# A change to a kernel

A Trainium2 kernel in raw Bass. Each change is traced through the code before it is run; then its result is given, and at the end why.

## The inputs

From the reference program:

~~~python
D_MODEL = 1024
BATCH = 1
SEQ = 256
DEPTH = 2
D_MIX = D_MODEL
DIFF_WIDTH = D_MIX // 2
DSA_WIDTH = D_MIX - DIFF_WIDTH
DIFF_HEADS = 4
DIFF_V_DIM = DIFF_WIDTH // DIFF_HEADS
DIFF_QK_DIM = DIFF_V_DIM // 2
DSA_HEADS = 4
DSA_HEAD_DIM = DSA_WIDTH // DSA_HEADS
IDX_HEADS = 8
IDX_DIM = 64
INDEX_TOPK = 256
ROPE_THETA = 500000.0
ROPE_FRACTION = 4
Q_BLOCK = 128
NORM_EPS = 1e-6
SUBLN_EPS = 1e-5
LN_EPS = 1e-6
SPLIT_SIZES = (
    DIFF_WIDTH, DIFF_WIDTH, DIFF_WIDTH, DIFF_WIDTH,
    DSA_WIDTH, DSA_WIDTH, DSA_WIDTH, DSA_WIDTH,
    IDX_HEADS * IDX_DIM, IDX_DIM, IDX_HEADS,
)
N_IN = sum(SPLIT_SIZES)
SPLIT_OFFSETS = [int(o) for o in np.cumsum(SPLIT_SIZES)[:-1]]
kernel_name = 'hybrid_diffattn_dsa_parallel_heads'
_drawn_inputs = setup_inputs
def setup_inputs(seed: int = 0) -> dict:
    key = jax.random.key(seed)
    ks = jax.random.split(key, 14)
    nrm = jax.random.normal
    f32 = jnp.float32
    return {
        'x': nrm(ks[0], (BATCH, SEQ, D_MODEL), f32),
        'positions': jnp.arange(SEQ, dtype=jnp.int32),
        'pre_norm_w': 1.0 + 0.02 * nrm(ks[1], (DEPTH, D_MODEL), f32),
        'post_norm_w': 1.0 + 0.02 * nrm(ks[2], (DEPTH, D_MODEL), f32),
        'w_in': nrm(ks[3], (DEPTH, D_MODEL, N_IN), f32) * D_MODEL ** -0.5,
        'w_out': nrm(ks[4], (DEPTH, D_MIX, D_MODEL), f32) * D_MIX ** -0.5,
        'lambda_q1': 0.1 * nrm(ks[5], (DEPTH, DIFF_QK_DIM), f32),
        'lambda_k1': 0.1 * nrm(ks[6], (DEPTH, DIFF_QK_DIM), f32),
        'lambda_q2': 0.1 * nrm(ks[7], (DEPTH, DIFF_QK_DIM), f32),
        'lambda_k2': 0.1 * nrm(ks[8], (DEPTH, DIFF_QK_DIM), f32),
        'diff_subln_w': 1.0 + 0.02 * nrm(ks[9], (DEPTH, DIFF_V_DIM), f32),
        'idx_k_norm_w': 1.0 + 0.02 * nrm(ks[10], (DEPTH, IDX_DIM), f32),
        'idx_k_norm_b': 0.02 * nrm(ks[11], (DEPTH, IDX_DIM), f32),
    }
def setup_inputs(seed=0):
    import zlib
    import numpy as np
    out = dict(_drawn_inputs(seed))
    spreads = {}
    factors = {}
    for name, (base, spread) in spreads.items():
        noise = np.random.default_rng([zlib.crc32(name.encode()), seed]).standard_normal(out[name].shape)
        drawn = base * np.exp(spread * noise) if base else spread * noise
        out[name] = __import__('jax').numpy.asarray(drawn.astype(out[name].dtype))
    for name, factor in factors.items():
        out[name] = (out[name] * factor).astype(out[name].dtype)
    return out
~~~

## The kernel

This version passes the check below. Parts that the changes do not touch are left out, as marked.

~~~python
from contextlib import ExitStack
import numpy as np
import concourse.bass as bass
from concourse import mybir
F32 = mybir.dt.float32
F32R = mybir.dt.float32r
I32 = mybir.dt.int32
ALU = mybir.AluOpType
ACT = mybir.ActivationFunctionType
AX = mybir.AxisListType
P = 128
DEPTH = 2
SEQ = 256
D_MODEL = 1024
WIDTH = 512
HEADS = 4
E = WIDTH // HEADS
DIFF_QK = E // 2
IDX_HEADS = 8
IDX_DIM = WIDTH // IDX_HEADS
N_IN = 9 * WIDTH + IDX_DIM + IDX_HEADS
TOPK = min(256, SEQ // 4)
ROPE_THETA = 500000.0
ROPE_FRACTION = 4
NORM_EPS, SUBLN_EPS, LN_EPS = 1e-6, 1e-5, 1e-6
BLOCKS = SEQ // P
KT = D_MODEL // P
FIRST_TILES = 2
SINGLE = 4
SPLIT = WIDTH // 2
CUTS = (slice(0, WIDTH), slice(WIDTH, D_MODEL))
LAST_CUTS = (slice(0, WIDTH), slice(WIDTH, WIDTH + SPLIT), slice(WIDTH + SPLIT, D_MODEL))
WARM_UP = 7
HALF = KT // 2
FREQ_AT = DEPTH * KT + DEPTH + BLOCKS
NEG = -1e30
TAKEN = -3e38
TAKEN_ABOVE = -2e38
IQ, MIXED, DG, SG, DQ, DK, SQ, SK, DV, SV = range(10)
PARTS = (8, 9, 3, 7, 0, 1, 4, 5, 2, 6)
TAIL_N = IDX_DIM + IDX_HEADS
CUT = (TAIL_N + WIDTH) // 2
WIDTHS = [CUT if c in (MIXED, DG) else WIDTH for c in range(10)]
CHUNKS = len(WIDTHS)
assert sum(WIDTHS) == N_IN
IN_UNITS = 2 * CHUNKS
UNITS = IN_UNITS + 4
GROUPS = BLOCKS * CHUNKS
RING = 4
assert UNITS % RING == 0
REST = [(c, b) for c in range(2, CHUNKS) for b in range(BLOCKS)]
def order(layer):
    return ([(0, 0), (0, 1), (1, 0), (1, 1)] if layer == 0 else [(0, 0), (1, 0), (0, 1), (1, 1)]) + REST
def place(layer, chunk, b):
    return order(layer).index((chunk, b))
HD = DIFF_QK // ROPE_FRACTION // 2
HS = E // ROPE_FRACTION // 2
NF = HD + HS
PRE_N = FREQ_AT + NF
XT_N = PRE_N + KT * SEQ
ROW = dict(lq1=DIFF_QK, lk1=DIFF_QK, lq2=DIFF_QK, lk2=DIFF_QK, ik_w=IDX_DIM, ik_b=IDX_DIM,
           post=D_MODEL, lam_init=1, one_minus=1)
AT = {}
for _name, _n in ROW.items():
    AT[_name] = (sum(ROW[x] for x in AT), sum(ROW[x] for x in AT) + _n)
ROW_N = sum(ROW.values())
T_IK, T_DK, T_PD0, T_PD1A, T_SK, T_PD1B = 4, 5, 7, 8, 9, 11
T_MD0, T_MD1, T_MS0, T_MS1 = 12, 13, 14, 15
T_USES = 16
PS0, PS1 = range(3, 5)
LANES = 32
SQUARES = P // LANES
S_IDX, S_DIFF0, S_DIFF1, S_DSA0, S_DSA1 = 0, 6, 8, 12, 13
S_USES = 15
SCORES_IN_O = (2, 3, 8, 9)
SCORES_IN_S = tuple(j for j in range(S_USES) if j not in SCORES_IN_O)
class Count:
    def __init__(self, sem, per_layer, before=0):
        self.sem, self.per_layer, self.before = sem, per_layer, before
    def at(self, layer, n):
        return layer * self.per_layer + (self.before + n)
def build_trunk(nc, x, x_t, rows, w_in, w_out, scratch, out):
    ctx = ExitStack()
    with ctx:
        def sb(name, shape, dt=F32):
            return ctx.enter_context(nc.sbuf_tensor(name, shape, dt))
        def pb(name, shape, dt=F32):
            return ctx.enter_context(nc.psum_tensor(name, shape, dt))
        def sem(name):
            return ctx.enter_context(nc.semaphore(name))
        def count(name, per_layer, before=0):
            return Count(sem(name), per_layer, before)
# ... lines 93 to 96 left out
        h_lo = sb("h_lo", [P, KT, SEQ], F32R)
        m_hi = sb("m_hi", [P, HALF, SEQ], F32R)
        m_lo = sb("m_lo", [P, HALF, SEQ], F32R)
        xres = sb("xres", [P, BLOCKS, D_MODEL])
        gate = sb("gate", [P, BLOCKS, 2, WIDTH])
# ... lines 102 to 107 left out
        ikT = sb("ikT", [P, SEQ])
        dqT = sb("dqT", [P, BLOCKS, HEADS, P])
        dkT = sb("dkT", [P, HEADS, SEQ])
        sqT = sb("sqT", [P, BLOCKS, HEADS, P])
        skT = iqT[:, :, :, :].rearrange("p b f t -> p (b f t)").rearrange("p (f s) -> p f s", f=HEADS)
        xt = sb("xt_pbuf", [P, XT_N])
        pbuf = xt[:, PRE_N:XT_N].rearrange("p (a n) -> p a n", n=WIDTH)
        pT = sb("pT", [P, 3, WIDTH])
        mixn = sb("mixn", [P, 2, WIDTH])
        work = [sb("work0", [P, P]), sb("work1", [P, SEQ])]
        top8 = sb("top8", [P, 8])
# ... lines 119 to 126 left out
        neg_half = st[:, 0:8]
        ms_x, rx, ry = st[:, 8:10], st[:, 10:12], st[:, 14:16]
        ms_o, ro = st[:, 16:24], st[:, 24:32]
        ep = st[:, 32:48]
        lam_s, lam_e, neg_lam = st[:, 48:50], st[:, 50:52], st[:, 52:53]
        ik_st, ik_mv, ik_r, ik_e = st[:, 56:68], st[:, 68:72], st[:, 72:74], st[:, 74:76]
        spare = st[:, 76:77]
        iw = st[:, 80:96]
        neg_max = st[:, 96:112]
        sums = st[:, 112:128]
        inv = st[:, 128:144]
        sum_sq = st[:, 144:152]
        subln = st[:, 152:153]
        rd, rs = st[:, 154:156], st[:, 156:158]
        squares = mixn[:, :, :].rearrange("p b n -> p (b n)")
        prob_buf = {PS0: dkT[:, 0:2, :].rearrange("p f t -> p (f t)"), PS1: dqT[:, :, :, :].rearrange("p b f t -> p (b f t)")}
        A = [pb("bank_a0", [P, WIDTH]), pb("bank_a1", [P, WIDTH])]
        S = [pb("bank_s0", [P, WIDTH]), pb("bank_s1", [P, WIDTH])]
        T = [pb("bank_t0", [P, WIDTH]), pb("bank_t1", [P, WIDTH])]
        O = [pb("bank_o0", [P, WIDTH]), pb("bank_o1", [P, WIDTH])]
        def score_bank(j):
            return O[j % 2] if j in SCORES_IN_O else S[j % 2]
        Y = [A, S]
        raw_landed = [count(f"raw_landed{i}", 16 * (UNITS // RING)) for i in range(RING)]
        hi_done = count("hi_done", UNITS)
        lo_done = count("lo_done", UNITS)
        corner_landed = [sem(f"corner_landed{c}") for c in range(2)]
        corner_hi = [sem(f"corner_hi{c}") for c in range(2)]
        corner_lo = sem("corner_lo")
        tile_landed = {k: sem(f"tile_landed{k}") for k in range(1, SINGLE - 1)}
        tile_hi, tile_lo = sem("tile_hi"), sem("tile_lo")
# ... lines 158 to 171 left out
        out_landed = sem("out_landed")
        t_filled = count("t_filled", T_USES, -T_IK)
        t_drained = count("t_drained", T_USES, -T_IK)
        s_filled = count("s_filled", S_USES)
        s_freed = count("s_freed", S_USES)
# ... lines 177 to 185 left out
        ro_ready = count("ro_ready", 2)
        ik_var = count("ik_var", 1)
        ik_rstd = count("ik_rstd", 1)
        ik_ready = count("ik_ready", 1)
        h_hi_done = count("h_hi_done", 4, -4)
        h_lo_done = count("h_lo_done", 4, -4)
        rope_done = count("rope_done", 5)
        iq_filled, iq_copied = sem("iq_filled"), sem("iq_copied")
        iq_squares, iq_landed = sem("iq_squares"), sem("iq_landed")
        dq_squares, sq_squares = count("dq_squares", 1), count("sq_squares", 1)
        iq_put = sem("iq_put")
        dq_put, sq_put = count("dq_put", 16 * SQUARES), count("sq_put", 16 * SQUARES)
        dq_landed, sq_landed = count("dq_landed", 16), count("sq_landed", 16)
        rq_ready = count("rq_ready", BLOCKS)
        prob_squares = count("prob_squares", 2)
        prob_put = {n: count(f"prob_put{n}", 16 * SQUARES) for n in range(PS0, PS1 + 1)}
        prob_landed = {n: count(f"prob_landed{n}", 16) for n in range(PS0, PS1 + 1)}
        subln_ready = count("subln_ready", 1)
        combined = count("combined", 3)
        mixn_ready = count("mixn_ready", 4, 2)
        lam_summed = count("lam_summed", 1)
        lam_exped = count("lam_exped", 1)
        y_split = sem("y_split")
        ident_ready = sem("ident_ready")
        neg_half_ready = sem("neg_half_ready")
        causal_ready = sem("causal_ready")
        angles_ready = sem("angles_ready")
        trig_ready = sem("trig_ready")
        pool_chain = count("pool_chain", POOL_STEPS)
        dve_chain = count("dve_chain", DVE_STEPS)
        pool_setup = sem("pool_setup")
        ends = (S[1], T[0])
        last_ms = st[:, 153:154]
        def chunk_width(u):
            return WIDTHS[u // 2] if u < IN_UNITS else WIDTH
        def unit(ring, u):
            return ring[:, u % RING, :, 0:chunk_width(u)]
        def weights(layer, u):
            if u < IN_UNITS:
                width = WIDTHS[u // 2]
                k0, c0, w = u % 2 * HALF * P, sum(WIDTHS[:u // 2]), w_in
            else:
                width = WIDTH
                k0, c0, w = (u - IN_UNITS) // 2 * HALF * P, (u - IN_UNITS) % 2 * WIDTH, w_out
            return w[layer, k0:k0 + HALF * P, c0:c0 + width].rearrange("(k p) n -> p k n", p=P)
        def param(name):
            a, b = AT[name]
            return prm[:, a:b]
        def bank_of(layer, g):
            if layer == 0 and g in (2, 3):
                return S[g - 2]
            if layer == 0 and g in (4, 5):
                return O[g - 4]
            return A[g % 2]
# ... lines 240 to 242 left out
        def x_at(k):
            return PRE_N + k * SEQ
        def tile(ring, k):
            return ring[:, 0, k:k + 1, :]
        def corner(ring, c):
            return ring[:, 0, 0, c * SPLIT:(c + 1) * SPLIT]
        def piece(ring, u, i):
            return ring[:, u, FIRST_TILES * i:FIRST_TILES * (i + 1), :]
        y_w = pbuf[:, :, :].rearrange("p (b a) n -> p b (a n)", b=BLOCKS)
        ik_tmp = pbuf[:, 1, 0:2 * BLOCKS * 2 * HD].rearrange("p (t b d) -> p t b d", t=2, b=BLOCKS)
        block = ctx.enter_context(nc.Block())
        @block.sync
        def _(sp):
            cuts = [0, x_at(1)] + [x_at(FIRST_TILES * q) for q in range(1, 4)] + [XT_N]
            def put(n, buf, written):
                for i in range(SQUARES):
                    to = scratch[n].rearrange("(j r) a (i c) -> i r a j c", j=SQUARES, i=SQUARES)[i]
                    sp.dma_start(to, buf[i * LANES:(i + 1) * LANES, :].rearrange("r (a j c) -> r a j c", j=SQUARES, c=LANES)).then_inc(written, 16)
            def put_probs(layer, n):
                sp.wait_ge(prob_squares.sem, prob_squares.at(layer, n - PS0 + 1))
                put(n, prob_buf[n], prob_put[n].sem)
            def get_probs(layer, n):
                sp.wait_ge(prob_put[n].sem, prob_put[n].at(layer, 16 * SQUARES))
                sp.wait_ge(o_filled.sem, o_filled.at(layer, 1 if n == PS0 else 2))
                dst = pT[:, 0, :] if n == PS0 else pT[:, 1:3, :].rearrange("p s n -> p (s n)")
                sp.dma_start(dst, scratch[n].rearrange("p a t -> p (a t)")).then_inc(prob_landed[n].sem, 16)
            def get(n, dst, landed):
                sp.dma_start(dst[:, :, :, :].rearrange("p b f t -> p (b f) t"), scratch[n]).then_inc(landed, 16)
            def turned(i):
                sp.dma_start(xt[:, cuts[i]:cuts[i + 1]], x_t[:, cuts[i]:cuts[i + 1]]).then_inc(xt_landed[i], 16)
            def first_tile(k, landed):
                sp.dma_start(tile(raw, k), weights(0, 0)[:, k:k + 1, :]).then_inc(landed, 16)
            turned(0)
            turned(1)
            first_tile(1, tile_landed[1])
            turned(2)
            first_tile(2, tile_landed[2])
            first_tile(3, raw_landed[0].sem)
            turned(3)
            sp.dma_start(piece(raw, 1, 0), weights(0, 1)[:, 0:FIRST_TILES, :]).then_inc(piece_landed, 16)
            turned(4)
            sp.dma_start(piece(raw, 1, 1), weights(0, 1)[:, FIRST_TILES:HALF, :]).then_inc(raw_landed[1].sem, 16)
            for u in range(2, RING):
                sp.dma_start(unit(raw, u), weights(0, u)).then_inc(raw_landed[u].sem, 16)
            for b in range(BLOCKS):
                sp.dma_start(xres[:, b, :], x[0, b * P:(b + 1) * P, :]).then_inc(x_landed[b], 16)
            for layer in range(DEPTH):
                for u in range(UNITS - RING):
                    if layer and u == 8:
                        sp.wait_ge(iq_squares, 1)
                        put(0, squares, iq_put)
                    if layer and u == 9:
                        sp.wait_ge(iq_put, 16 * SQUARES)
                        get(0, iqT, iq_landed)
                    if u == 13:
                        sp.wait_ge(dq_squares.sem, dq_squares.at(layer, 1))
                        put(1, squares, dq_put.sem)
                    if u == 14:
                        sp.wait_ge(dq_put.sem, dq_put.at(layer, 16 * SQUARES))
                        get(1, dqT, dq_landed.sem)
                    if u == 16:
                        sp.wait_ge(sq_squares.sem, sq_squares.at(layer, 1))
                        put(2, squares, sq_put.sem)
                    if u == 17:
                        sp.wait_ge(sq_put.sem, sq_put.at(layer, 16 * SQUARES))
                        get(2, sqT, sq_landed.sem)
                    sp.wait_ge(lo_done.sem, lo_done.at(layer, u + 1))
                    sp.dma_start(unit(raw, u + RING), weights(layer, u + RING)).then_inc(raw_landed[u % RING].sem, 16)
                    if layer == 0 and u == 1:
                        sp.dma_start(prm[:, :], rows[0:1, :].to_broadcast([P, ROW_N])).then_inc(prm_landed.sem, 16)
                for u in range(RING):
                    if u == 0:
                        put_probs(layer, PS0)
                    if u == 1:
                        get_probs(layer, PS0)
                    if u == 2:
                        put_probs(layer, PS1)
                        get_probs(layer, PS1)
                    if layer < DEPTH - 1:
                        sp.wait_ge(lo_done.sem, lo_done.at(layer, UNITS - RING + u + 1))
                        sp.dma_start(unit(raw, u), weights(layer + 1, u)).then_inc(raw_landed[u].sem, 16)
                if layer < DEPTH - 1:
                    sp.wait_ge(y_read.sem, y_read.at(layer, 2))
                    sp.dma_start(prm[:, :], rows[layer + 1:layer + 2, :].to_broadcast([P, ROW_N])).then_inc(prm_landed.sem, 16)
            for b in range(BLOCKS):
                cuts = LAST_CUTS if b == 1 else CUTS
                for n, part in enumerate(cuts):
                    sp.wait_ge(x_ready.sem, x_ready.at(DEPTH, 2 * b + n + 1))
                    sp.dma_start(out[0, b * P:(b + 1) * P, part], xres[:, b, part]).then_inc(out_landed, 16)
            sp.wait_ge(out_landed, 16 * (len(CUTS) + len(LAST_CUTS)))
        @block.tensor
        def _(pe):
            def turn_x(layer, b):
                for n in range(2):
                    pe.wait_ge(x_ready.sem, x_ready.at(layer, 2 * b + n + 1))
                    pe.wait_ge(t_drained.sem, t_drained.at(layer, 2 * b + n - 1))
                    for k in range(HALF):
                        at = (HALF * n + k) * P
                        mm = pe.transpose(T[n][:, k * P:(k + 1) * P], xres[:, b, at:at + P], ident[:, :])
                    mm.then_inc(t_filled.sem, 1)
            def body(layer):
                def bank_t(j):
                    if layer or j >= T_IK + 2:
                        pe.wait_ge(t_drained.sem, t_drained.at(layer, j - 1))
                    return T[j % 2]
                def bank_s(j):
                    if j < 2:
                        pe.wait_ge(y_read.sem, y_read.at(layer, 0))
                    elif j == 2:
                        pe.wait_ge(mixn_ready.sem, mixn_ready.at(layer, 0))
                    elif j in SCORES_IN_S:
                        before = max(i for i in SCORES_IN_S if i < j and i % 2 == j % 2)
                        pe.wait_ge(s_freed.sem, s_freed.at(layer, before + 1))
                    return score_bank(j)
                def turn(j, parts):
                    bank = bank_t(j)
                    for n, part in enumerate(parts):
                        mm = pe.transpose(bank[:, n * P:(n + 1) * P], part, ident[:, :])
                    mm.then_inc(t_filled.sem, 1)
                def turn_nat(j, slot, rope):
                    pe.wait_ge(rope_done.sem, rope_done.at(layer, rope))
                    for n in range(2):
                        turn(j + n, [nat[:, slot, b, f * P:(f + 1) * P] for f in (2 * n, 2 * n + 1) for b in range(BLOCKS)])
# ... lines 366 to 384 left out
                def opening():
                    def step(x, w, b, ks, stop=False, part=slice(0, WIDTH)):
                        for k in ks:
                            mm = pe.matmul(A[b][:, part], x[:, k, b * P:(b + 1) * P], w[:, k // HALF, k % HALF, part],
                                           start=x is h_hi and w is w_hi and k == 0 and part.start == 0, stop=stop and k == KT - 1)
                        return mm
# ... lines 391 to 440 left out
                def first(g):
                    if layer == 0 and g < 6:
                        pass
                    elif layer == 0 and g < 8:
                        pe.wait_ge(proj_moved.sem, proj_moved.at(layer, g - 5))
                    elif g < 2:
                        pe.wait_ge(y_read.sem, y_read.at(layer, -1))
                    else:
                        pe.wait_ge(proj_moved.sem, proj_moved.at(layer, g - 1))
                    mm = part_of(g, 0)
                    if order(layer)[g][1] == 1:
                        mm.then_inc(first_half_used.sem, 1)
                def second(g):
                    part_of(g, 1).then_inc(proj_done.sem, 1)
# ... lines 455 to 472 left out
                def dsa_scores(j, b, heads):
                    bank, n = bank_s(j), P * (b + 1)
                    for i, h in enumerate(heads):
                        mm = pe.matmul(bank[:, i * n:(i + 1) * n], sqT[:, b, h, :],
                                       skT[:, h, 0:n], start=True, stop=True)
                    mm.then_inc(s_filled.sem, 1)
                def turn_probs(j, use, b, heads):
                    n = P * (b + 1)
                    turn(j, [pbuf[:, use % 4, i * n + t * P:i * n + (t + 1) * P] for i in range(heads) for t in range(b + 1)])
                def values(o, b, v, tiles, moved):
                    pe.wait_ge(proj_moved.sem, proj_moved.at(layer, moved))
                    pe.wait_ge(mixn_ready.sem, mixn_ready.at(layer, o - 1))
                    for h, parts in enumerate(tiles):
                        for t, part in enumerate(parts):
                            mm = pe.matmul(O[o % 2][:, h * E:(h + 1) * E], part, v[:, t, h * E:(h + 1) * E],
                                           start=(t == 0), stop=(t == len(parts) - 1))
                    mm.then_inc(o_filled.sem, 1)
                def slot(i, n):
                    return pT[:, i, n * P:(n + 1) * P]
                def turn_mix(j, i, o):
                    pe.wait_ge(mixn_ready.sem, mixn_ready.at(layer, o + 1))
                    turn(j, [mixn[:, i, k * P:(k + 1) * P] for k in range(HALF)])
                def out_part(half, b, n):
                    x_hi, x_lo = (m_hi, m_lo) if half == 0 else (h_hi, h_lo)
                    u, tok = IN_UNITS + 2 * half + n, slice(b * P, (b + 1) * P)
                    split = layer == DEPTH - 1 and (b, n) == (1, 1)
                    pe.wait_ge(lo_done.sem, lo_done.at(layer, u + 1))
                    for j, bank in enumerate(ends if split else Y[b][n:n + 1]):
                        width = SPLIT if split else WIDTH
                        part = slice(j * width, (j + 1) * width)
                        for i, (x, w) in enumerate(((x_hi, w_hi), (x_lo, w_hi), (x_hi, w_lo))):
                            for kk in range(HALF):
                                mm = pe.matmul(bank[:, 0:width], x[:, kk, tok], w[:, u % RING, kk, part],
                                               start=half == 0 and i == 0 and kk == 0,
                                               stop=half == 1 and i == 2 and kk == HALF - 1)
                        if split and half == 1 and j == 0:
                            mm.then_inc(y_split, 1)
                    return mm
# ... lines 511 to 533 left out
                first(8)
                pe.wait_ge(t_drained.sem, t_drained.at(layer, T_IK + 1))
                if layer:
                    pe.wait_ge(iq_landed, 16)
# ... lines 538 to 552 left out
                first(13)
                pe.wait_ge(t_drained.sem, t_drained.at(layer, T_DK + 2))
                pe.wait_ge(dq_landed.sem, dq_landed.at(layer, dq_landed.per_layer))
                diff_scores(6, 0, range(HEADS))
                diff_scores(8, 1, (0, 1))
                second(13)
# ... lines 559 to 561 left out
                pe.wait_ge(combined.sem, combined.at(layer, 1))
                turn_probs(T_PD0, 6, 0, HEADS)
                diff_scores(10, 1, (2, 3))
                second(15)
# ... lines 566 to 572 left out
                turn_probs(T_PD1B, 10, 1, 2)
                pe.wait_ge(t_drained.sem, t_drained.at(layer, T_SK + 2))
                pe.wait_ge(sq_landed.sem, sq_landed.at(layer, sq_landed.per_layer))
                dsa_scores(12, 0, range(HEADS))
                pe.wait_ge(t_drained.sem, t_drained.at(layer, T_PD0 + 1))
                values(0, 0, v_diff, [[slot(0, h)] for h in range(HEADS)], place(layer, DV, 0) + 1)
                second(17)
                first(18)
                dsa_scores(13, 1, (0, 1))
                dsa_scores(14, 1, (2, 3))
                pe.wait_ge(t_drained.sem, t_drained.at(layer, T_PD1B + 1))
                values(1, 1, v_diff, [[slot(1 + h // 2, 2 * (h % 2) + t) for t in range(2)] for h in range(HEADS)],
                       place(layer, DV, 1) + 1)
                second(18)
                turn_mix(T_MD0, 0, 0)
                first(19)
                second(19)
                turn_mix(T_MD1, 1, 1)
                pe.wait_ge(prob_landed[PS0].sem, prob_landed[PS0].at(layer, 16))
                values(2, 0, v_dsa, [[slot(0, h)] for h in range(HEADS)], place(layer, SV, 0) + 1)
                pe.wait_ge(t_drained.sem, t_drained.at(layer, T_MD0 + 1))
                out_part(0, 0, 0)
                turn_mix(T_MS0, 0, 2)
                pe.wait_ge(proj_moved.sem, proj_moved.at(layer, GROUPS))
                out_part(0, 0, 1)
                pe.wait_ge(t_drained.sem, t_drained.at(layer, T_MS0 + 1))
                out_part(1, 0, 0)
                pe.wait_ge(prob_landed[PS1].sem, prob_landed[PS1].at(layer, 16))
                values(3, 1, v_dsa, [[slot(1 + h // 2, 2 * (h % 2) + t) for t in range(2)] for h in range(HEADS)],
                       place(layer, SV, 1) + 1)
                out_part(1, 0, 1).then_inc(y_done.sem, 1)
                pe.wait_ge(t_drained.sem, t_drained.at(layer, T_MD1 + 1))
                out_part(0, 1, 0).then_inc(out_unit_used.sem, 1)
                turn_mix(T_MS1, 1, 3)
                out_part(0, 1, 1).then_inc(out_unit_used.sem, 1)
                pe.wait_ge(t_drained.sem, t_drained.at(layer, T_MS1 + 1))
                out_part(1, 1, 0).then_inc(out_unit_used.sem, 1)
                if layer < DEPTH - 1:
                    turn_x(layer + 1, 0)
                out_part(1, 1, 1).then_inc(y_done.sem, 1)
            pe.wait_ge(warm_ready, 1)
            for _ in range(WARM_UP):
                pe.matmul(O[0][:, 0:P], mixn[:, 0, 0:P], mixn[:, 0, 0:P], start=True, stop=True)
            pe.wait_ge(ident_ready, 1)
            for layer in range(DEPTH):
                body(layer)
        @block.scalar
        def _(act):
            def split_hi(layer, u):
                if u >= RING:
                    v = u - RING
                    if v % 2 == 0:
                        act.wait_ge(first_half_used.sem, first_half_used.at(layer, v // 2 + 1))
                    else:
                        act.wait_ge(proj_done.sem, proj_done.at(layer, place(layer, v // 2, 1) + 1))
                act.wait_ge(raw_landed[u % RING].sem, raw_landed[u % RING].at(layer, 16 * (u // RING + 1)))
                act.activation(unit(w_hi, u), unit(raw, u), ACT.Copy).then_inc(hi_done.sem, 1)
            def x_hi(layer, b):
                for n in range(2):
                    j = 2 * b + n
                    act.wait_ge(t_drained.sem, t_drained.at(layer, j + 1))
                    act.activation(h_hi[:, HALF * n:HALF * (n + 1), b * P:(b + 1) * P],
                                   pT[:, j % 3, :].rearrange("p (k t) -> p k t", k=HALF), ACT.Copy).then_inc(h_hi_done.sem, 1)
            def square_x(layer, b):
                if layer:
                    act.wait_ge(x_ready.sem, x_ready.at(layer, 2 * b + 2))
                else:
                    act.wait_ge(x_landed[b], 16)
                act.activation(nat[:, b, :, :].rearrange("p a n -> p (a n)"), xres[:, b, :], ACT.Square,
                               accum_out=ms_x[:, b:b + 1]).then_inc(x_squared.sem, 1)
            def turned(k):
                act.activation(h_hi[:, k, :], xt[:, x_at(k):x_at(k + 1)], ACT.Copy, scale=pre[:, 0, k:k + 1]).then_inc(turned_hi, 1)
            def high(part, landed, done):
                act.wait_ge(landed, 16)
                act.activation(part(w_hi), part(raw), ACT.Copy).then_inc(done, 1)
# ... lines 648 to 671 left out
                def relu(j):
                    act.wait_ge(s_filled.sem, s_filled.at(layer, j + 1))
                    if j >= 4:
                        act.wait_ge(idx_used.sem, idx_used.at(layer, j - 3))
                    act.activation(pbuf[:, j % 4, :], score_bank(j)[:, :], ACT.Relu).then_inc(s_freed.sem, 1)
                def exps(j, b, n_rows):
                    n, r = P * (b + 1), 4 * (j % 4)
                    act.wait_ge(s_freed.sem, s_freed.at(layer, j + 1))
                    for i in range(n_rows):
                        terms = pbuf[:, j % 4, i * n:(i + 1) * n]
                        ins = act.activation(terms, terms, ACT.Exp, scale=-1.0,
                                             bias=neg_max[:, r + i:r + i + 1], accum_out=sums[:, r + i:r + i + 1])
                    ins.then_inc(exps_done.sem, 1)
                def square_o(b):
                    act.wait_ge(o_filled.sem, o_filled.at(layer, b + 1))
                    for h in range(HEADS):
                        ins = act.activation(mixn[:, b, h * E:(h + 1) * E], O[b][:, h * E:(h + 1) * E], ACT.Square,
                                             accum_out=ms_o[:, HEADS * b + h:HEADS * b + h + 1])
                    ins.then_inc(o_squared.sem, 1)
                def square_y(b, n):
                    def square(bank, width, total, at=0):
                        act.activation(nat[:, b, n, at:at + width], bank[:, 0:width], ACT.Square, scale=D_MODEL ** -0.5,
                                       accum_out=total).then_inc(y_squared.sem, 1)
# ... lines 695 to 819 left out
        def _(dve):
            steps = [0]
            def split_lo(layer, u):
                dve.wait_ge(hi_done.sem, hi_done.at(layer, u + 1))
                dve.tensor_tensor(unit(w_lo, u), unit(raw, u), unit(w_hi, u).bitcast(F32), ALU.subtract).then_inc(lo_done.sem, 1)
            def drain_x(layer, b):
                for n in range(2):
# ... lines 827 to 831 left out
                    dve.tensor_tensor(pT[:, j % 3, :].rearrange("p (k t) -> p k t", k=HALF),
                                      T[j % 2][:, :].rearrange("p (k t) -> p k t", k=HALF), w, ALU.mult).then_inc(t_drained.sem, 1)
                for n in range(2):
                    j = 2 * b + n
                    dve.wait_ge(h_hi_done.sem, h_hi_done.at(layer, j + 1))
                    part = (slice(None), slice(HALF * n, HALF * (n + 1)), slice(b * P, (b + 1) * P))
                    dve.tensor_tensor(h_lo[part], pT[:, j % 3, :].rearrange("p (k t) -> p k t", k=HALF),
                                      h_hi[part].bitcast(F32), ALU.subtract).then_inc(h_lo_done.sem, 1)
            def body(layer):
                steps[0] = 0
                def mark(ins):
                    steps[0] += 1
                    ins.then_inc(dve_chain.sem, 1)
                def settle():
                    dve.wait_ge(dve_chain.sem, dve_chain.at(layer, steps[0]))
                def link(ins):
                    mark(ins)
                    settle()
                def drain(j, dst, scale=None):
                    dve.wait_ge(t_filled.sem, t_filled.at(layer, j + 1))
                    if scale is None:
                        ins = dve.tensor_copy(dst, T[j % 2][:, 0:dst.free_size()])
                    else:
                        ins = dve.tensor_scalar(dst, T[j % 2][:, :], scale, None, ALU.mult)
                    ins.then_inc(t_drained.sem, 1)
                def drain_pair(j, dst, scale=None):
                    for n in range(2):
                        drain(j + n, dst[:, 2 * n:2 * n + 2, :].rearrange("p f t -> p (f t)"), scale)
                def turn_squares(slot, rope, done):
                    dve.wait_ge(rope_done.sem, rope_done.at(layer, rope))
                    dve.transpose(squares, nat[:, slot, :, :].rearrange("p b n -> p (b n)")).then_inc(done, 1)
                def turn_probs(n, use):
                    dve.wait_ge(exps_done.sem, exps_done.at(layer, use + 1 - S_DIFF0))
                    probs = pbuf[:, 0, :] if n == PS0 else pbuf[:, 1:3, :].rearrange("p s n -> p (s n)")
                    dve.transpose(prob_buf[n], probs).then_inc(prob_squares.sem, 1)
                def drain_mix(j, dst_hi, dst_lo, b, weight=None):
                    dve.wait_ge(t_filled.sem, t_filled.at(layer, j + 1))
                    part = (slice(None), slice(0, HALF), slice(b * P, (b + 1) * P))
                    src = T[j % 2][:, :].rearrange("p (k t) -> p k t", k=HALF)
                    if weight is None:
                        link(dve.tensor_copy(dst_hi[part], src))
                        ins = dve.tensor_tensor(dst_lo[part], src, dst_hi[part].bitcast(F32), ALU.subtract)
                    else:
                        link(dve.tensor_scalar(dst_hi[part], src, weight, None, ALU.mult))
                        ins = dve.scalar_tensor_tensor(out=dst_lo[part], in0=src, scalar=weight, in1=dst_hi[part].bitcast(F32),
                                                       op0=ALU.mult, op1=ALU.subtract)
                    ins.then_inc(t_drained.sem, 1)
                def index_key():
                    dve.wait_ge(proj_moved.sem, proj_moved.at(layer, place(layer, MIXED, 1) + 1))
                    for b in range(BLOCKS):
                        mark(dve.bn_stats(ik_st[:, 6 * b:6 * b + 6], ikn[:, b, 0:IDX_DIM]))
                    mark(dve.tensor_scalar(iw.rearrange("p (b h) -> p b h", b=BLOCKS), ikn[:, :, IDX_DIM:IDX_DIM + IDX_HEADS],
                                           IDX_HEADS ** -0.5 * IDX_DIM ** -0.5, None, ALU.mult))
                    settle()
                    for b in range(BLOCKS):
                        ins = dve.bn_aggr(ik_mv[:, 2 * b:2 * b + 2], ik_st[:, 6 * b:6 * b + 6])
                        if b == 0:
                            mark(ins)
                    ins.then_inc(ik_var.sem, 1)
                    dve.wait_ge(ik_rstd.sem, ik_rstd.at(layer, 1))
                    k = ik2[:, :, 0, :]
                    for b in range(BLOCKS):
                        mark(dve.tensor_scalar(ik2[:, b, 0, :], ikn[:, b, 0:IDX_DIM], ik_mv[:, 2 * b:2 * b + 1],
                                               ik_r[:, b:b + 1], ALU.subtract, ALU.mult))
                    settle()
                    wide = [P, BLOCKS, IDX_DIM]
                    link(dve.tensor_tensor(k, k, param("ik_w")[:, None, :].to_broadcast(wide), ALU.mult))
                    link(dve.tensor_tensor(k, k, param("ik_b")[:, None, :].to_broadcast(wide), ALU.add))
                    cos = tab[:, 0, :].rearrange("p (b h d) -> p b h d", b=BLOCKS, d=2 * HD)[:, :, 0, :]
                    sin = tab[:, 1, :].rearrange("p (b h d) -> p b h d", b=BLOCKS, d=2 * HD)[:, :, 0, :]
                    c = ik_tmp[:, 0]
                    s = ik_tmp[:, 1]
                    mark(dve.tensor_tensor(c, k[:, :, 0:2 * HD], cos, ALU.mult))
                    mark(dve.tensor_tensor(s[:, :, 0:HD], k[:, :, HD:2 * HD], sin[:, :, 0:HD], ALU.mult))
                    mark(dve.tensor_tensor(s[:, :, HD:2 * HD], k[:, :, 0:HD], sin[:, :, HD:2 * HD], ALU.mult))
                    settle()
                    link(dve.tensor_tensor(k[:, :, 0:2 * HD], c, s, ALU.add))
                    dve.tensor_copy(ik2[:, :, 1, :], k).then_inc(ik_ready.sem, 1)
                def index_sum(j, b, heads):
# ... lines 911 to 921 left out
                def choose(b, rounds):
                    for _ in range(rounds):
                        link(dve.max(top8[:, :], work[b][:, :]))
                        link(dve.match_replace(work[b][:, :], top8[:, :], work[b][:, :], TAKEN))
                def mask_unchosen(b):
                    link(dve.tensor_scalar(work[b][:, :], work[b][:, :], TAKEN_ABOVE, NEG, ALU.is_gt, ALU.mult))
                    if b == 0:
                        link(dve.tensor_tensor(work[b][:, :], work[b][:, :], causal[:, P:SEQ], ALU.min))
# ... lines 930 to 953 left out
                def gated(o, scalars):
                    b, mixer = o % 2, o // 2
                    for h in range(HEADS):
                        part = slice(h * E, (h + 1) * E)
                        ins = dve.scalar_tensor_tensor(out=mixn[:, b, part], in0=O[b][:, part], scalar=scalars[h],
                                                       in1=gate[:, b, mixer, part], op0=ALU.mult, op1=ALU.mult)
                    ins.then_inc(mixn_ready.sem, 1)
                def gate_diff(b):
                    dve.wait_ge(ro_ready.sem, ro_ready.at(layer, b + 1))
                    gated(b, [ro[:, HEADS * b + h:HEADS * b + h + 1] for h in range(HEADS)])
                def gate_dsa(b):
                    for use in ((12,), (13, 14))[b]:
                        r, n = 4 * (use % 4), 4 if b == 0 else 2
                        mark(dve.reciprocal(inv[:, r:r + n], sums[:, r:r + n]))
                    settle()
                    dve.wait_ge(o_filled.sem, o_filled.at(layer, 3 + b))
                    gated(2 + b, [inv[:, (h if b == 0 else 4 * (1 + h // 2) + h % 2):][:, 0:1] for h in range(HEADS)])
                def weight_y(b):
                    def weigh(bank, part):
                        return dve.tensor_tensor(y_w[:, b, part], bank[:, 0:part.stop - part.start], param("post")[:, part], ALU.mult)
                    dve.wait_ge(y_squared.sem, y_squared.at(layer, 2 * b + 1))
                    weigh(Y[b][0], slice(0, WIDTH))
                    if layer == DEPTH - 1 and b == 1:
                        dve.wait_ge(y_squared.sem, y_squared.at(layer, 4))
                        weigh(ends[0], slice(WIDTH, WIDTH + SPLIT))
                        dve.wait_ge(y_squared.sem, y_squared.at(layer, 5))
                        ins = weigh(ends[1], slice(WIDTH + SPLIT, D_MODEL))
                    else:
                        dve.wait_ge(y_squared.sem, y_squared.at(layer, 2 * b + 2))
                        ins = weigh(Y[b][1], slice(WIDTH, D_MODEL))
                    ins.then_inc(y_read.sem, 1)
                def residual(b):
                    dve.wait_ge(y_read.sem, y_read.at(layer, b + 1))
                    dve.wait_ge(ry_ready.sem, ry_ready.at(layer, b + 1))
                    for part in (LAST_CUTS if layer == DEPTH - 1 and b == 1 else CUTS):
                        dve.scalar_tensor_tensor(out=xres[:, b, part], in0=y_w[:, b, part], scalar=ry[:, b:b + 1],
                                                 in1=xres[:, b, part], op0=ALU.mult, op1=ALU.add).then_inc(x_ready.sem, 1)
# ... lines 991 to 1023 left out
                if layer:
                    dve.wait_ge(iq_put, 16 * SQUARES)
                turn_squares(1, 2, dq_squares.sem)
                choose(0, 4)
# ... lines 1028 to 1038 left out
                dve.wait_ge(lam_exped.sem, lam_exped.at(layer, 1))
                link(dve.tensor_tensor(neg_lam, lam_e[:, 1:2], lam_e[:, 0:1], ALU.subtract))
                link(dve.tensor_tensor(neg_lam, neg_lam, param("lam_init"), ALU.subtract))
                combine(6, 0, HEADS, 0)
                mask_scores(8, 1, 2, causal[:, :])
                mask_scores(9, 1, 2, causal[:, :])
                dve.wait_ge(dq_put.sem, dq_put.at(layer, 16 * SQUARES))
                turn_squares(1, 4, sq_squares.sem)
                split_lo(layer, 16)
# ... lines 1048 to 1057 left out
                drain_pair(T_SK, skT)
                split_lo(layer, 18)
                drain(T_PD1B, pT[:, 2, :])
                mask_scores(12, 0, 4, work[0][:, :])
                split_lo(layer, 19)
                turn_probs(PS0, 12)
                split_lo(layer, 20)
                gate_diff(0)
                split_lo(layer, 21)
                mask_scores(13, 1, 2, work[1][:, :])
                mask_scores(14, 1, 2, work[1][:, :])
                turn_probs(PS1, 14)
                dve.wait_ge(subln_ready.sem, subln_ready.at(layer, 1))
                drain_mix(T_MD0, m_hi, m_lo, 0, subln)
                gate_diff(1)
                split_lo(layer, 22)
                gate_dsa(0)
                drain_mix(T_MD1, m_hi, m_lo, 1, subln)
                drain_mix(T_MS0, h_hi, h_lo, 0)
                split_lo(layer, 23)
                gate_dsa(1)
                weight_y(0)
                residual(0)
                drain_mix(T_MS1, h_hi, h_lo, 1)
                if layer < DEPTH - 1:
                    split_lo(layer + 1, 0)
                    split_lo(layer + 1, 1)
                    drain_x(layer + 1, 0)
                weight_y(1)
                if layer < DEPTH - 1:
                    split_lo(layer + 1, 2)
                residual(1)
                assert steps[0] == DVE_STEPS, steps[0]
            dve.memset(mixn[:, 0, 0:P], 0.0).then_inc(warm_ready, 1)
            dve.nop().then_inc(out_unit_used.sem, out_unit_used.before)
            dve.nop().then_inc(y_done.sem, y_done.before)
            dve.nop().then_inc(y_read.sem, y_read.before)
            dve.nop().then_inc(mixn_ready.sem, mixn_ready.before)
            def low_turned(k):
                dve.wait_ge(turned_hi, k + 1)
                dve.scalar_tensor_tensor(out=h_lo[:, k, :], in0=xt[:, x_at(k):x_at(k + 1)], scalar=pre[:, 0, k:k + 1],
                                         in1=h_hi[:, k, :].bitcast(F32), op0=ALU.mult, op1=ALU.subtract).then_inc(turned_lo, 1)
            def low(part, hi, n, done):
                dve.wait_ge(hi, n)
                dve.tensor_tensor(part(w_lo), part(raw), part(w_hi).bitcast(F32), ALU.subtract).then_inc(done, 1)
            dve.wait_ge(corner_landed[0], 16)
            dve.tensor_copy(corner(w_hi, 0), corner(raw, 0)).then_inc(corner_hi[0], 1)
# ... lines 1105 to 1123 left out
        def _(pool):
            steps, setup = [0], [0]
            def root_x(layer, b):
                pool.wait_ge(x_squared.sem, x_squared.at(layer, b + 1))
                mean = ep[:, 4 + b:5 + b]
                pool.tensor_scalar(mean, ms_x[:, b:b + 1], 1.0 / D_MODEL, NORM_EPS, ALU.mult, ALU.add).then_inc(mean_ready.sem, 1)
                pool.wait_ge(mean_ready.sem, mean_ready.at(layer, b + 1))
                pool.tensor_tensor(rx[:, b:b + 1], mean, neg_half[:, 0:1], ALU.pow).then_inc(rx_ready.sem, 1)
                pool.wait_ge(rx_ready.sem, rx_ready.at(layer, b + 1))
                pool.tensor_scalar(rd[:, b:b + 1], rx[:, b:b + 1], DIFF_QK ** -0.5, None, ALU.mult)
                pool.tensor_scalar(rs[:, b:b + 1], rx[:, b:b + 1], E ** -0.5, None, ALU.mult).then_inc(rq_ready.sem, 1)
            def settle_setup(ins):
                setup[0] += 1
                ins.then_inc(pool_setup, 1)
                pool.wait_ge(pool_setup, setup[0])
# ... lines 1139 to 1166 left out
            def body(layer):
                steps[0] = 0
                def link(ins):
                    steps[0] += 1
                    ins.then_inc(pool_chain.sem, 1)
                    pool.wait_ge(pool_chain.sem, pool_chain.at(layer, steps[0]))
                def inverse_root(dst, src, floor, tmp, signal):
                    link(pool.tensor_tensor(tmp, src, floor, ALU.add))
                    pool.tensor_tensor(dst, tmp, neg_half[:, 0:dst.free_size()], ALU.pow).then_inc(signal.sem, 1)
# ... lines 1176 to 1193 left out
                pool.wait_ge(prm_landed.sem, prm_landed.at(layer, 16))
                pool.tensor_scalar(subln, subln_in[:, layer:layer + 1], param("one_minus"), E ** 0.5, ALU.mult, ALU.mult).then_inc(subln_ready.sem, 1)
                pool.wait_ge(ik_var.sem, ik_var.at(layer, 1))
                link(pool.tensor_scalar(ik_e, ik_mv[:, 1:4:2], LN_EPS, None, ALU.add))
# ... lines 1198 to 1234 left out
DVE_STEPS = 81
POOL_STEPS = 22
def kernel(x, positions, pre_norm_w, post_norm_w, w_in, w_out, lambda_q1, lambda_k1, lambda_q2, lambda_k2,
# ... lines 1238 to 1241 left out
    freqs = np.concatenate([np.float32(ROPE_THETA) ** (-np.arange(0, 2 * n, 2, dtype=np.float32) / np.float32(2 * n))
                            for n in (HD, HS)]).astype(np.float32)[None, :]
    init = [0.8 - 0.6 * math.exp(-0.3 * layer) for layer in range(DEPTH)]
    consts = np.array([[v, 1.0 - v] for v in init], np.float32)
    f = np.ascontiguousarray
    x_t = np.asarray(x).reshape(SEQ, KT, P).transpose(2, 1, 0).reshape(P, KT * SEQ)
    pos = f(np.asarray(positions).reshape(BLOCKS, P).T).view(np.float32)
    w_cols = np.concatenate([np.asarray(w_in)[:, :, p * WIDTH:min((p + 1) * WIDTH, N_IN)] for p in PARTS], axis=2)
    arrays = {
        "x": f(x), "x_t": f(np.concatenate([np.asarray(pre_norm_w).reshape(DEPTH * KT, P).T, np.asarray(diff_subln_w).T, pos,
                                                        np.broadcast_to(freqs, (P, NF)), x_t], axis=1)),
        "rows": f(np.concatenate([np.asarray(a) for a in (lambda_q1, lambda_k1, lambda_q2, lambda_k2,
                                                          idx_k_norm_w, idx_k_norm_b, post_norm_w)] + [consts], axis=1)),
        "w_in": f(w_cols), "w_out": f(w_out),
    }
    nc = bacc.Bacc("TRN2", target_bir_lowering=False, num_devices=1)
    args = [nc.dram_tensor(f"in_{name}", a.shape, mybir.dt.from_np(a.dtype), kind="ExternalInput").ap() for name, a in arrays.items()]
    result = nc.dram_tensor("out", (1, SEQ, D_MODEL), F32, kind="ExternalOutput").ap()
    scratch = [nc.dram_tensor(f"turned{i}", (P, HEADS if i == PS0 else BLOCKS * HEADS, P), F32).ap() for i in range(PS1 + 1)]
    build_trunk(nc, *args, scratch, result)
    r = run_bass_kernel_spmd(nc, [{f"in_{name}": a for name, a in arrays.items()}], core_ids=[0])
    return r.results[0]["out"]
~~~

## The check

Each version is built for the chip and then run in the instruction-level simulator with its race detector on. The run must end, and the outputs must be finite and agree with the reference within bounds. A version can fail by a data race, a semaphore race, a deadlock, NaN or inf, wrong values, a read of memory that it has not written, or a refusal by the build. The simulator fills memory that was never written with NaN and refuses most reads of bytes that still belong to an earlier tile.

## Change 1, to the kernel above

~~~diff
--- before.py
+++ after.py
@@ -65,9 +65,9 @@
     AT[_name] = (sum(ROW[x] for x in AT), sum(ROW[x] for x in AT) + _n)
 ROW_N = sum(ROW.values())
 T_IK, T_DK, T_PD0, T_PD1A, T_SK, T_PD1B = 4, 5, 7, 8, 9, 11
-T_MD0, T_MD1, T_MS0, T_MS1 = 12, 13, 14, 15
-T_USES = 16
-PS0, PS1 = range(3, 5)
+T_MD0, T_MS0, T_MS1 = 12, 13, 14
+T_USES = 15
+PS0, MD1S, PS1 = range(3, 6)
 LANES = 32
 SQUARES = P // LANES
 S_IDX, S_DIFF0, S_DIFF1, S_DSA0, S_DSA1 = 0, 6, 8, 12, 13
@@ -139,6 +139,7 @@
         subln = st[:, 152:153]
         rd, rs = st[:, 154:156], st[:, 156:158]
         squares = mixn[:, :, :].rearrange("p b n -> p (b n)")
+        mix_buf, mix_turned = (sqT[:, i, :, :].rearrange("p f t -> p (f t)") for i in range(2))
         prob_buf = {PS0: dkT[:, 0:2, :].rearrange("p f t -> p (f t)"), PS1: dqT[:, :, :, :].rearrange("p b f t -> p (b f t)")}
         A = [pb("bank_a0", [P, WIDTH]), pb("bank_a1", [P, WIDTH])]
         S = [pb("bank_s0", [P, WIDTH]), pb("bank_s1", [P, WIDTH])]
@@ -198,8 +199,10 @@
         dq_landed, sq_landed = count("dq_landed", 16), count("sq_landed", 16)
         rq_ready = count("rq_ready", BLOCKS)
         prob_squares = count("prob_squares", 2)
-        prob_put = {n: count(f"prob_put{n}", 16 * SQUARES) for n in range(PS0, PS1 + 1)}
-        prob_landed = {n: count(f"prob_landed{n}", 16) for n in range(PS0, PS1 + 1)}
+        prob_put = {n: count(f"prob_put{n}", 16 * SQUARES) for n in (PS0, PS1)}
+        prob_landed = {n: count(f"prob_landed{n}", 16) for n in (PS0, PS1)}
+        mix_squares, mix_put, mix_landed = count("mix_squares", 1), count("mix_put", 16 * SQUARES), count("mix_landed", 16)
+        mix_split = count("mix_split", 1)
         subln_ready = count("subln_ready", 1)
         combined = count("combined", 3)
         mixn_ready = count("mixn_ready", 4, 2)
@@ -214,7 +217,7 @@
         pool_chain = count("pool_chain", POOL_STEPS)
         dve_chain = count("dve_chain", DVE_STEPS)
         pool_setup = sem("pool_setup")
-        ends = (S[1], T[0])
+        ends = (S[1], T[1])
         last_ms = st[:, 153:154]
         def chunk_width(u):
             return WIDTHS[u // 2] if u < IN_UNITS else WIDTH
@@ -259,7 +262,7 @@
                     to = scratch[n].rearrange("(j r) a (i c) -> i r a j c", j=SQUARES, i=SQUARES)[i]
                     sp.dma_start(to, buf[i * LANES:(i + 1) * LANES, :].rearrange("r (a j c) -> r a j c", j=SQUARES, c=LANES)).then_inc(written, 16)
             def put_probs(layer, n):
-                sp.wait_ge(prob_squares.sem, prob_squares.at(layer, n - PS0 + 1))
+                sp.wait_ge(prob_squares.sem, prob_squares.at(layer, 1 if n == PS0 else 2))
                 put(n, prob_buf[n], prob_put[n].sem)
             def get_probs(layer, n):
                 sp.wait_ge(prob_put[n].sem, prob_put[n].at(layer, 16 * SQUARES))
@@ -317,7 +320,12 @@
                         get_probs(layer, PS0)
                     if u == 2:
                         put_probs(layer, PS1)
+                        sp.wait_ge(mix_squares.sem, mix_squares.at(layer, 1))
+                        put(MD1S, mix_buf, mix_put.sem)
                         get_probs(layer, PS1)
+                    if u == 3:
+                        sp.wait_ge(mix_put.sem, mix_put.at(layer, 16 * SQUARES))
+                        sp.dma_start(mix_turned, scratch[MD1S].rearrange("p a t -> p (a t)")).then_inc(mix_landed.sem, 16)
                     if layer < DEPTH - 1:
                         sp.wait_ge(lo_done.sem, lo_done.at(layer, UNITS - RING + u + 1))
                         sp.dma_start(unit(raw, u), weights(layer + 1, u)).then_inc(raw_landed[u].sem, 16)
@@ -587,7 +595,6 @@
                 turn_mix(T_MD0, 0, 0)
                 first(19)
                 second(19)
-                turn_mix(T_MD1, 1, 1)
                 pe.wait_ge(prob_landed[PS0].sem, prob_landed[PS0].at(layer, 16))
                 values(2, 0, v_dsa, [[slot(0, h)] for h in range(HEADS)], place(layer, SV, 0) + 1)
                 pe.wait_ge(t_drained.sem, t_drained.at(layer, T_MD0 + 1))
@@ -601,7 +608,7 @@
                 values(3, 1, v_dsa, [[slot(1 + h // 2, 2 * (h % 2) + t) for t in range(2)] for h in range(HEADS)],
                        place(layer, SV, 1) + 1)
                 out_part(1, 0, 1).then_inc(y_done.sem, 1)
-                pe.wait_ge(t_drained.sem, t_drained.at(layer, T_MD1 + 1))
+                pe.wait_ge(mix_split.sem, mix_split.at(layer, 1))
                 out_part(0, 1, 0).then_inc(out_unit_used.sem, 1)
                 turn_mix(T_MS1, 1, 3)
                 out_part(0, 1, 1).then_inc(out_unit_used.sem, 1)
@@ -876,6 +883,16 @@
                         ins = dve.scalar_tensor_tensor(out=dst_lo[part], in0=src, scalar=weight, in1=dst_hi[part].bitcast(F32),
                                                        op0=ALU.mult, op1=ALU.subtract)
                     ins.then_inc(t_drained.sem, 1)
+                def turn_mix():
+                    dve.wait_ge(mixn_ready.sem, mixn_ready.at(layer, 2))
+                    dve.transpose(mix_buf, mixn[:, 1, :]).then_inc(mix_squares.sem, 1)
+                def split_mix():
+                    dve.wait_ge(mix_landed.sem, mix_landed.at(layer, 16))
+                    part = (slice(None), slice(0, HALF), slice(P, 2 * P))
+                    src = mix_turned.rearrange("p (k t) -> p k t", k=HALF)
+                    link(dve.tensor_scalar(m_hi[part], src, subln, None, ALU.mult))
+                    dve.scalar_tensor_tensor(out=m_lo[part], in0=src, scalar=subln, in1=m_hi[part].bitcast(F32),
+                                             op0=ALU.mult, op1=ALU.subtract).then_inc(mix_split.sem, 1)
                 def index_key():
                     dve.wait_ge(proj_moved.sem, proj_moved.at(layer, place(layer, MIXED, 1) + 1))
                     for b in range(BLOCKS):
@@ -1070,11 +1087,12 @@
                 dve.wait_ge(subln_ready.sem, subln_ready.at(layer, 1))
                 drain_mix(T_MD0, m_hi, m_lo, 0, subln)
                 gate_diff(1)
+                turn_mix()
+                gate_dsa(0)
                 split_lo(layer, 22)
-                gate_dsa(0)
-                drain_mix(T_MD1, m_hi, m_lo, 1, subln)
                 drain_mix(T_MS0, h_hi, h_lo, 0)
                 split_lo(layer, 23)
+                split_mix()
                 gate_dsa(1)
                 weight_y(0)
                 residual(0)
@@ -1257,7 +1275,7 @@
     nc = bacc.Bacc("TRN2", target_bir_lowering=False, num_devices=1)
     args = [nc.dram_tensor(f"in_{name}", a.shape, mybir.dt.from_np(a.dtype), kind="ExternalInput").ap() for name, a in arrays.items()]
     result = nc.dram_tensor("out", (1, SEQ, D_MODEL), F32, kind="ExternalOutput").ap()
-    scratch = [nc.dram_tensor(f"turned{i}", (P, HEADS if i == PS0 else BLOCKS * HEADS, P), F32).ap() for i in range(PS1 + 1)]
+    scratch = [nc.dram_tensor(f"turned{i}", (P, HEADS if i in (PS0, MD1S) else BLOCKS * HEADS, P), F32).ap() for i in range(PS1 + 1)]
     build_trunk(nc, *args, scratch, result)
     r = run_bass_kernel_spmd(nc, [{f"in_{name}": a for name, a in arrays.items()}], core_ids=[0])
     return r.results[0]["out"]
~~~

### Trace

1. The diff, hunk by hunk.
   - Constants: `T_MD1` goes, `T_MS0, T_MS1` become 13 and 14, `T_USES` 15, `PS0, MD1S, PS1` = 3, 4, 5.
   - `mix_buf`, `mix_turned`: views of `sqT[:, 0]` and `sqT[:, 1]`, each [128, 512] F32.
   - Semaphores: `prob_put`/`prob_landed` keyed by (3, 5); new `mix_squares`, `mix_put`, `mix_landed`, `mix_split`.
   - `ends` becomes `(S[1], T[1])`.
   - SP: `put_probs` count; at `u == 2` a put of `mix_buf`, at `u == 3` a read back of `scratch[MD1S]`.
   - PE: `turn_mix(T_MD1, 1, 1)` removed; the wait on `T_MD1 + 1` becomes one on `mix_split`.
   - DVE: new `turn_mix` and `split_mix`; `gate_dsa(0)` moves before `split_lo(layer, 22)`; one `drain_mix` removed.
   - Host: scratch 4 has HEADS in its middle dimension.

2. Use counts of T. Layer 0 makes uses 4 to 14, which is 11. `at(1, 0)` is 15 - 4 = 11, so the counters agree between layers. Banks: T_PD1B 11 is in T[1], T_MD0 12 in T[0], T_MS0 13 in T[1], T_MS1 14 in T[0]. `bank_t(j)` waits for `t_drained.at(layer, j - 1)`, so uses up to j - 2 are drained, and the same parity's last use is j - 2. This holds for 12, 13 and 14. DVE drains in the order MD0, MS0, MS1, so counts and uses correspond.

3. With T_USES odd, is the crossing into layer 1 safe? `turn_x(1, 0)` with n = 0 writes T[0] and waits `at(1, -1)` = 10, which covers uses 4 to 13 only. The last user of T[0] is now use 14, so that wait alone is one short. Earlier on the same PE queue stands `pe.wait_ge(t_drained.sem, t_drained.at(layer, T_MS1 + 1))`, value 15 - 4 = 11, before `out_part(1, 1, 0)` and so before `turn_x`. Use 14 is drained by then. For n = 1, T[1] last held use 13. The crossing is covered by that older wait.

4. `ends` with T[1]. In the last layer `out_part(0, 1, 1)` writes T[1] with `split` true. T[1]'s last use is T_MS0, and PE has passed `t_drained.at(layer, T_MS0 + 1)` before `out_part(1, 0, 0)`. At the same time DVE may read T_MS1 in T[0], a different bank, so the PSUM collision rule of the Trainium skill (PSUM page) is not touched. `weight_y` takes its bank from `ends[1]`, so the reader follows the change; `square_y` is partly left out.

5. Who still uses `sqT` when DVE writes `mix_buf`? PE reads it in `dsa_scores` 12, 13, 14. DVE calls `turn_mix()` after `gate_diff(1)`, which waits `ro_ready.at(layer, 2)`. The printed link is `square_o(1)`, waiting `o_filled.at(layer, 2)`, which `values(1, ...)` raises; on PE that call comes after `dsa_scores(14, 1, (2, 3))`. Matmuls start and complete in program order, by the skill's TensorE page. The Pool lines between `o_squared` and `ro_ready` are left out, but another path exists: `turn_probs(PS1, 14)` waits `exps_done` for use 14, and `exps` waits `s_freed.at(layer, 15)`, given for a score bank PE had filled. The reads precede the write. The landing DMA of `sqT` precedes the reads through `sq_landed`.

6. `mix_turned` is written by the SP DMA at `u == 3`, after `mix_put`, itself after `mix_squares` from DVE, so the same order covers the PE reads of `sqT[:, 1]`. `mix_buf` is fully written by one transpose before the put; `mix_turned` is fully written, 512 columns on 128 partitions, before `split_mix`, which waits `mix_landed.at(layer, 16)`. No bytes are read unwritten.

7. Is the round trip the right transpose? DVE transposes 32 by 32 blocks (skill, VectorE page): `mix_buf[32i+r, 128a+32j+c]` = `mixn[32i+c, 1, 128a+32j+r]`. `put` sends this to `scratch[4][32j+r, a, 32i+c]`. So `scratch[4][p, a, t]` = `mixn[t, 1, 128a+p]`. Corner case i = 3, j = 3, r = c = 31: entry [127, a, 127] takes token 127, column 128a+127. The read back as `p (a t)` and `split_mix`'s `"p (k t)"` give m_hi[p, k, 128+t], what the PE transposes gave. The shape (128, 4, 128) fits j = 4, c = 32, a = 4. Scratch index 5 keeps eight blocks for PS1.

8. `put_probs` counts: formerly n - PS0 + 1 gave 1 and 2; with PS1 = 5 that expression would give 3, and the new expression gives 1 and 2. `get_probs` and `turn_probs` compare with PS0, unchanged. Consistent.

9. `turn_mix` on DVE waits `mixn_ready.at(layer, 2)`: in layer 0 the value is 2 + 2 = 4, given by the opening nop (2), `gate_diff(0)` and `gate_diff(1)`. So the read follows the write with a semaphore, and the queue's missing data fence does not matter. Later `gate_dsa(1)` overwrites `mixn[:, 1]`; the transpose is earlier on the same in-order DVE queue, and `split_mix` between them has waited for data derived from its completion. PE's removed transpose was the only other reader there. `gate_dsa(0)` overwrites `mixn[:, 0]`; `drain_mix(T_MD0, ...)` has waited for PE's read of it.

10. Does moving `gate_dsa(0)` ahead of `split_lo(22)` close a cycle? It waits `o_filled.at(layer, 3)`, from `values(2)`. That needs `prob_landed[PS0]`: SP issues it at `u == 1`, after `lo_done` for unit 20 at `u == 0`, and `split_lo(20)` comes earlier on DVE. It also needs groups through 19, whose units stop at 19, and `proj_moved`. The first PE use of unit 22 is `out_part(1, 0, 0)`, after `values(2)`. `split_hi(22)` and (23) wait on `first_half_used`, `proj_done` and `raw_landed`, not on low parts. The ACT and `move` order is partly left out; no printed line there asks for `lo_done` 23.

11. SP at `u == 2`: put of PS1, then `mix_squares`. That needs `gate_diff(1)`, then `values(1)`, which needs no PS1 landing. Next `get_probs(PS1)`, then in layer 0 `lo_done` for unit 22, met by `split_lo(22)`, which is ahead of `split_mix`. At `u == 3` the mix read is issued before the wait for unit 23, and `split_lo(23)` is ahead of `split_mix` anyway. PE needs `mix_split` only after `out_part(1, 0, 1)`. `drain_mix(T_MS0)` needs `mixn_ready` 3 from `gate_dsa(0)`, already issued. `gate_dsa(1)` needs `values(3)`, on PE before the `mix_split` wait. No circle appears.

12. `split_mix` itself: `link(...)` waits for the m_hi write, then m_lo is written and `mix_split` raised, so PE's wait covers both. Operands are SBUF at partition 0, scalar `subln` already waited through `subln_ready`; the forms match `drain_mix`. Chain steps: one `link` removed with T_MD1, one added, so 81 stays. `mix_put` gets 4 × 16 = 64 a layer and is awaited in full.

13. Layer 1 reuse. `get(2, sqT, ...)` at u = 17 follows `sq_squares` from DVE, which follows `split_mix` of layer 0 in program order; that had waited `mix_landed`, and its reads are complete through later waits on `mix_split` by PE. SP had waited `mix_put` itself, so the put's reads of `mix_buf` are done. `scratch[4]` is rewritten only after layer 1's `mix_squares`, which follows DVE's wait for layer 0's `mix_landed`. m_hi's layer 0 readers on PE precede layer 1's fills, which DVE awaits before `split_mix`.

14. Forecast. The riskiest new access is the DVE transpose into `sqT[:, 0]`, closed by `gate_diff(1)` following `values(1)`, with the T[0] crossing of step 3 next, closed by the `T_MS1 + 1` wait. No failure follows from the printed lines; some left-out ACT and Pool order remains as the doubt. A pass is expected.

Verdict before the run: it passes the check (chance of passing: 88 in 100).

### Result

The version passed the check. It also gave the right result on a Trainium2 chip.

## Why change 1 passed

A near version failed with a data race:

~~~text
PsumBankConflict: PSUM bank conflict (core 0): DVE READ(bank_t0) and the earlier PE WRITE(bank_t0) both use PSUM bank 4, partitions 0-31, and nothing orders them: the earlier instruction is PE instruction #1381 and engine DVE is only synchronized with PE instructions through #1365.
Prior Instruction I-2058 :  PE Matmult out=[dt.float32@bank_t0_set:[[512, 128], [1, 256]]] in=[dt.float32r@w_hi_set+3840:[[8192, 128], [1, 256]], dt.float32r@m_hi_set+896:[[1024, 128], [1, 128]]] start_tensor_calc=False stop_tensor_calc=False tile_size=(128, 128) tile_position=(0, 0) 
[cut]
~~~

From that version to this one:

~~~diff
--- before.py
+++ after.py
@@ -218,5 +218,5 @@
         dve_chain = count("dve_chain", DVE_STEPS)
         pool_setup = sem("pool_setup")
-        ends = (S[1], T[0])
+        ends = (S[1], T[1])
         last_ms = st[:, 153:154]
         def chunk_width(u):
~~~

Dropping `T_MD1` shifts `T_MS1` from use 15 to use 14, so its bank, by `T[j % 2]`, moves from `T[1]` to `T[0]`. In the last layer `out_part(0, 1, 1)` writes its second half into `ends[1]`. It stands between `turn_mix(T_MS1, 1, 3)` and `pe.wait_ge(t_drained.sem, t_drained.at(layer, T_MS1 + 1))`, so PE may write `ends[1]` while DVE's `drain_mix(T_MS1, h_hi, h_lo, 1)` still reads the bank of `T_MS1`. Nothing orders those two; only different banks keep them apart.

`ends = (S[1], T[1])` does that. `T[1]` was last used by `T_MS0`, which PE awaited before `out_part(1, 0, 0)`.

The near version kept `T[0]`. Its message shows a matmul of `m_hi` with `w_hi`, 256 columns wide, writing `bank_t0`, the split half of `out_part(0, 1, 1)`, against a DVE read of `bank_t0`, likely the drain of `T_MS1`. DVE was synchronized with PE only through #1365, the write was #1381. The rule that two engines may not use one PSUM bank and quadrant at once comes from the message and the Trainium skill's PSUM page, which calls it a hardware error; the near version on a chip: not run.

The trace in hindsight. Step 4 decided it: it named the unordered DVE read of `T_MS1` in `T[0]` beside PE's write of `T[1]`, and the drained `T_MS0`. Step 14 ranks the wrong place: it names the transpose into `sqT[:, 0]` riskiest and the `T[0]` crossing next, while the near version broke at `ends`. Step 9 says `split_mix` "has waited for data derived from its completion"; that holds, through `mix_landed`. The numbers recount: 11 uses in layer 0, `at(1, 0)` = 11, 64 per put. Step 5 leaned on left-out Pool lines and gave a second path that is printed only in part, since the lines that raise `s_freed` for use 14 are left out; steps 4 and 10 left `square_y` and the ACT order open. The pass shows no deadlock in the simulator, and the chip gave the right result.

To carry over. When a PSUM use is removed from a sequence whose bank is chosen by index parity, recheck every bank named by hand against the new parity of uses still being drained when it is written.
